# A change to a kernel

A Trainium2 kernel in raw Bass. Each change is traced through the code before it is run; then its result is given, and at the end why.

## The inputs

From the reference program:

~~~python
D_MODEL = 1024
BATCH = 1
SEQ = 256
DEPTH = 1
D_CONV = D_MODEL
CONV_WIDTH = 3
N_HEADS = 16
HEAD_DIM = 64
D_ATTN = N_HEADS * HEAD_DIM
ATTN_PATTERNS = ((128, 1), (512, 4), (2048, 16))
QB = 128
IN_COLS = 4 * D_CONV + 4 * D_ATTN + 2 * D_MODEL
EPS = 1e-6
DEPTH_2 = 2
N_MEM = 256
MAIN_W = 3 * D_MODEL // 4
N_HEADS_2 = MAIN_W // HEAD_DIM
MEM_HEADS = 4
MEM_W = D_MODEL - MAIN_W
MEM_HEAD_DIM = MEM_W // MEM_HEADS
MIX_W = MAIN_W + MEM_W
NSA_KV_HEADS = 1
NSA_KV_W = NSA_KV_HEADS * HEAD_DIM
CMP_LEN = 32
CMP_STRIDE = 16
CMP_HIDDEN = 4 * HEAD_DIM
SLC_BLOCK = 64
SLC_TOPK = 16
WINDOW = 512
NSA_Q_CHUNK = 64
FORCE_SCORE = 1.0e4
MOBA_BLOCK = 256
MOBA_TOPK = 3
MOBA_Q_CHUNK = 8
REL_BUCKETS = 32
REL_MAX_DIST = 128
D_FF = 2816
CONV_W = 3
N_A = DEPTH_2 // 2
N_B = DEPTH_2 - N_A
ALPHA = (2.0 * DEPTH_2) ** 0.25
BETA = (8.0 * DEPTH_2) ** -0.25
LN_EPS = 1e-5
NEG_INF = -1e30
TINY = 1e-30
A_IN = sum(A_IN_SIZES)
B_IN_SIZES = (MAIN_W, MEM_W)
B_IN = sum(B_IN_SIZES)
def setup_inputs(seed=0):
    out = dict(first_inputs(seed))
    for name, value in second_inputs(seed + 1).items():
        if name != "x":
            out[name + "_2"] = value
    return out
def setup_inputs(seed=0):
    import zlib
    import numpy as np
    out = dict(_drawn_inputs(seed))
    spreads = {}
    factors = {'norm_g': 3.77,
     'b_merge': 8.0,
     'final_g': 2.834,
     'a_cmp_pe_k_2': 8.0,
     'a_cmp_w1_k_2': 3.04,
     'a_cmp_w2_k_2': 3.168,
     'a_cmp_pe_v_2': 5.93,
     'a_w_mem_kv_2': 2.859,
     'b_w_mem_kv_2': 2.878,
     'ffn_conv_b_2': 8.0}
    for name, (base, spread) in spreads.items():
        noise = np.random.default_rng([zlib.crc32(name.encode()), seed]).standard_normal(out[name].shape)
        drawn = base * np.exp(spread * noise) if base else spread * noise
        out[name] = jnp.asarray(drawn.astype(out[name].dtype))
    for name, factor in factors.items():
        out[name] = (out[name] * factor).astype(out[name].dtype)
    return out
~~~

## The kernel

This version passes the check below. Parts that the changes do not touch are left out, as marked.

~~~python
from contextlib import ExitStack
import numpy as np
import concourse.bass as bass
from concourse import mybir
F32 = mybir.dt.float32
F32R = mybir.dt.float32r
BF16 = mybir.dt.bfloat16
ALU = mybir.AluOpType
ACT = mybir.ActivationFunctionType
AX = mybir.AxisListType
P = 128
T = 256
NT = T // P
D = 1024
KT = D // P
DH = 64
PAIRS1 = 8
PAIRS2 = 6
NCMP = 15
# ... lines 20 to 24 left out
TINY = 1e-30
# ... lines 26 to 29 left out
CAUSAL = P + T
# ... lines 31 to 49 left out
FILL_BLOCK = (6, 7, 8, 9)
PAIR_BANK = (5, 6, 4, 7, 6, 6, 6, 6, 6, 6)
# ... lines 52 to 57 left out
def pair_at(n):
    return B_CMP + n
# ... lines 60 to 68 left out
    before = b - RING
# ... lines 70 to 83 left out
    earlier = len(range(home_of(b), B_DEEP, RING)) if home_of(b) < RING else 0
# ... lines 85 to 87 left out
class Chain:
    def __init__(self, engine, sem, per=0):
        self.engine, self.sem, self.per, self.n, self.i = engine, sem, per, 0, 0
    def begin(self, i, owed=0):
        self.i, self.n = i, -owed
    def link(self, instruction):
        self.n += 1
        instruction.then_inc(self.sem, 1)
        self.engine.wait_ge(self.sem, self.i * self.per + self.n if self.per else self.n)
    def end(self, owed=0):
        assert self.n == self.per - owed, self.n
def build_program(nc, a):
    ctx = ExitStack()
    with ctx:
        def sb(name, shape, dt=F32):
            return ctx.enter_context(nc.sbuf_tensor("sb_" + name, shape, dt))
# ... lines 104 to 106 left out
        bank = [two_banks[n // 2][:, n % 2 * 512:(n % 2 + 1) * 512] for n in range(4)]
# ... lines 108 to 128 left out
        qall = gates[:, 1]
# ... lines 130 to 138 left out
        vc = [sb("vc", [P, DH])]
        g_nsa = sb("g_nsa", [P, NT, 36])
# ... lines 141 to 144 left out
        w2 = sb("w2", [P, 2, 2, DH])
        pe_kv = sb("pe_kv", [P, 2, 16])
        sc = sb("sc", [P, 2, 2, 512])
        pr = sb("pr", [P, 2, 2, 512])
# ... lines 149 to 155 stand in the diff
        rden = sb("rden", [P, 12])
        rg = sb("rg", [P, 12])
        t_a = sb("t_a", [P, T])
        t_b = sb("t_b", [P, T])
        t_c = sb("t_c", [P, T])
        t_dg = sb("t_dg", [P, 4, T])
        t_d, t_e, t_f, t_g = [t_dg[:, n, :] for n in range(4)]
        ident = sb("ident", [P, P])
        zeros = sb("zeros", [P, 512], BF16)
        relb = sb("relb", [33, 2 * PAIRS2])
# ... lines 166 to 172 stand in the diff
        relf = sc[0:2 * PAIRS2, 1, 0, :]
        hid_rows = sc[:, 1, 1, :]
        cmp_w = [a4.rearrange("p a (b c) -> p (a b) c", c=P) for a4 in
                 (pr[:, 1], sc[:, 0], sc[:, 1], memf[:, 0:4, :], memf[:, 4:8, :],
# ... lines 177 to 179 left out
        for n in (2, 3, 0):
            place = slice(n * D + SLOT_SHIFT, (n + 1) * D + SLOT_SHIFT)
            for slots, f in ((wh, flat[0]), (wl, flat[1])):
                slots.append(f[:, place].rearrange("p (k c) -> p k c", c=P))
        prs = [pr, memf[:, :, :].rearrange("p (b h s) t -> p b h (s t)", b=2, h=2)]
# ... lines 185 to 188 left out
        split_h, split_l, used = sem("split_h"), sem("split_l"), sem("used")
# ... lines 190 to 198 left out
        S = {}
        norms = ["n0", "n1", "n2", "n3", "n4", "n5"]
        per_norm = {"sum": 2, "mean": 2, "var": 2, "rstd": 2, "z": 4, "x": 2, "half": 2, "off": 2,
                    "turned": KT, "xf": 6, "xf_act": 2, "xh": KT, "xl": KT}
# ... lines 203 to 217 left out
        for ph in ("p1", "p3", "p5", "pm3", "pm5"):
            for what in ("s", "max", "exp", "prob", "turned", "pt_act", "pt_dve", "o", "oh", "ol"):
# ... lines 220 to 228 left out
        v_pair, prc_clear = sem("v_pair"), sem("prc_clear")
        v_up = [sem("v1_up"), sem("v2_up")]
        cmp_in = sem("cmp_in")
        for what in ("blk", "hid_up", "hid_out", "hid_in", "hid", "w2", "cmp", "q", "gate", "gate_in",
                     "fill", "parts", "rg", "prob_pool", "prob_last"):
            S["p3", what] = sem(f"p3_{what}")
# ... lines 235 to 239 left out
        def s384(t):
            return slice(0, P) if t == 0 else slice(P, CAUSAL)
        @block.sync
        def _(sp):
# ... lines 244 to 300 left out
            for n in range(2):
                cols = slice(n * 512, (n + 1) * 512)
# ... lines 303 to 306 left out
        def _(pool):
            chain = Chain(pool, pch)
            pool.memset(half[:, :], -0.5).then_inc(set_up, 1)
            chain.link(pool.memset(ident[:, :], 0.0))
            pool.affine_select(out=ident[:, :], in_=ident[:, :], compare_op=ALU.not_equal, fill=1.0,
# ... lines 312 to 315 left out
            def rstd(nm, t, eps):
                norm_wait(pool, nm, "var", t + 1)
                chain.link(pool.tensor_scalar(st[:, 8 + t:9 + t], st[:, 6 + t:7 + t], 1.0 / D, eps,
                                              ALU.mult, ALU.add))
# ... lines 320 to 332 left out
            pool.wait_ge(used, 2)
            alibi(0)
            def pick_values(i):
                if not isinstance(i, int) or i:
                    pool.wait_ge(S["p1", "o"], i)
                pool.tensor_copy(v_s[:, :, :], v_all[:, :, bass.ds(i * P, P)]).then_inc(v_pair, 1)
# ... lines 339 to 345 stand in the diff
            pool.dma_start(rel_rows, relf[:, :]).then_inc(rel_out, 16)
            with pool.Fori(1, PAIRS1) as i:
                alibi(i)
# ... lines 349 to 358 left out
            relative("p3", 0, 12)
            for t in range(NT):
                rstd("n1", t, EPS_RMS)
# ... lines 362 to 368 stand in the diff
                                   ).then_inc(S["p3", "prob_pool"], 1)
                if i < PAIRS2 - 1:
                    for h in range(2):
                        for t in range(NT):
                            c = 4 + 2 * h + t
                            p = prs[i % 2][:, 1, h, s384(t)]
                            pool.tensor_scalar(p, p, rg[:, c:c + 1], None, ALU.mult
# ... lines 376 to 392 left out
        def _(act):
            chain = Chain(act, ach)
            def make_high(b, more=0, slot=None):
                act.wait_ge(landed[home_of(b)], (loads_of(b) + more) * 16)
                act.activation(wh[slot_of(b) if slot is None else slot][:, :, :], raw[home_of(b)][:, :, :], ACT.Copy).then_inc(split_h, 1)
            def refill(i, b, per=RING):
                if isinstance(i, int):
# ... lines 400 to 402 left out
                    act.wait_ge(used, used_before(b + RING))
                    make_high(b + RING)
                    return
                act.wait_ge(used, i * per + (b + 1))
# ... lines 407 to 417 left out
            def norm_high(nm, g, b):
                shift = [0.0 if b is None else gbt[:, b, k:k + 1] for k in range(KT)]
                for k in range(KT):
                    norm_wait(act, nm, "turned", k // 2 * 2 + 2)
                    if k in (4, 5) and nm not in ("n0", "n3"):
                        norm_wait(act, nm, "xf", 2)
                    act.activation(xh[:, k, :], turned_x(nm, k), ACT.Identity, scale=gbt[:, g, k:k + 1],
                                   bias=shift[k]).then_inc(S[nm, "xh"], 1)
                for k in (6, 7):
                    act.activation(xf[:, k, :], turned_x(nm, k), ACT.Identity, scale=gbt[:, g, k:k + 1],
                                   bias=shift[k]).then_inc(S[nm, "xf_act"], 1)
            def exps(ph, branch, h, causal=True, to=pr):
                for t in range(NT):
# ... lines 431 to 433 left out
                    act.activation(to[:, branch, h, cols], src, ACT.Exp, bias=mx[:, c:c + 1], scale=-1.0,
                                   accum_out=den[:, c:c + 1]).then_inc(S[ph, "exp"], 1)
# ... lines 436 to 442 left out
            def raw_high(k):
# ... lines 444 to 448 left out
                act.activation(xh[:, k, cols], xf[:, k, cols], ACT.Copy).then_inc(S["n0", "xh"], 1)
            act.wait_ge(first_x, 2)
            act.activation(xh[:, 0, 0:P], xf[:, 0, 0:P], ACT.Copy).then_inc(first_x, 1)
# ... lines 452 to 462 left out
            norm_wait(act, "n0", "turned", KT)
# ... lines 464 to 470 left out
            act.activation(t_d[:, :], bank[0][:, 0:T], ACT.Copy).then_inc(spread_s, 1)
            act.wait_ge(consts_in, 16 * 7)
            act.activation(bmh[:, :, :], bm[:, :, :], ACT.Copy, scale=0.5).then_inc(ach, 1)
            chain.n += 1
            act.wait_ge(ach, chain.n)
            def scaled_high(k):
                act.wait_ge(used, k + 1)
                act.wait_ge(p1_xm, k + 1)
                act.activation(xh[:, k, :], xf[:, k, :], ACT.Copy).then_inc(p1_xh, 1)
# ... lines 480 to 488 left out
            def turned_out(i):
                act.wait_ge(S["p1", "turned"], i * 2 + 1)
# ... lines 491 to 496 left out
            def first(i):
                def made(p):
                    act.wait_ge(used, i * PER1 + (B_FIRST + p + 1))
# ... lines 500 to 506 left out
                act.activation(k_s[:, :], bank[1][:, 0:T], ACT.Copy).then_inc(S["p1", "free_act"], 1)
                again(1)
                made(2)
                act.activation(t_a[:, :], bank[2][:, 0:T], ACT.Copy).then_inc(S["p1", "free_act"], 1)
# ... lines 511 to 525 left out
                act.activation(t_c[:, :], bank[2][:, 0:T], ACT.Tanh, scale=0.5).then_inc(S["p1", "tz"], 1)
                again(5)
                made(6)
                act.activation(t_d[:, :], bank[0][:, 0:T], ACT.Tanh, scale=0.5).then_inc(S["p1", "ta"], 1)
# ... lines 530 to 534 left out
                act.activation(gates[:, 0, bass.ds(i, 1), :], bank[1][:, 0:T].unsqueeze(1), ACT.Tanh,
                               scale=0.5, bias=bmh[:, 0, bass.ds(i, 1)]).then_inc(S["p1", "free_act"], 1)
# ... lines 537 to 540 left out
                act.activation(gates[:, 1, bass.ds(i, 1), :], bank[2][:, 0:T].unsqueeze(1), ACT.Tanh,
                               scale=0.5, bias=bmh[:, 1, bass.ds(i, 1)]).then_inc(S["p1", "free_act"], 1)
# ... lines 543 to 547 left out
            def merge(i, buf=0):
                act.wait_ge(S["p2", "m"], i + 1)
                act.activation(mh[:, buf, :], t_c[:, :], ACT.Copy, scale=0.5).then_inc(S["p2", "mh"], 1)
            for j in range(KT // 2):
# ... lines 552 to 560 left out
                if j:
                    act.wait_ge(used, b + 5)
# ... lines 563 to 569 left out
                if j < 2:
                    part = slice(j * KT // 2, (j + 1) * KT // 2)
                    act.activation(memh[:, part, :], memf[:, part, :], ACT.Copy).then_inc(mem_h, 1)
# ... lines 573 to 575 left out
            def memory_keys(b):
                act.wait_ge(used, b + 2)
                for n in range(2):
                    act.activation(km[:, n, :], bank[2 + n][:, 0:T], ACT.Copy).then_inc(kv_free, 1)
# ... lines 580 to 584 left out
            def pt_evac(ph, want, dst, src):
                act.wait_ge(S[ph, "turned"], want)
                act.activation(dst, src, ACT.Copy).then_inc(S[ph, "pt_act"], 1)
            def o_high(ph, i, j, b):
                act.wait_ge(S[ph, "o"], i + 1)
                act.activation(oh[:, bass.ds(j, 1), :], bank[b][:, 0:T].unsqueeze(1), ACT.Copy
# ... lines 591 to 613 left out
            act.wait_ge(used, b + 2)
            act.activation(ks2[0:DH, CMP:], bank[1][0:DH, 0:T], ACT.Copy).then_inc(S["p3", "free_act"], 1)
            act.activation(ks2[DH:P, CMP:], bank[1][0:DH, 0:T], ACT.Copy).then_inc(S["p3", "free_act"], 1)
            act.activation(kw2[0:DH, :], bank[1][DH:P, 0:T], ACT.Copy).then_inc(S["p3", "free_act"], 1)
            act.activation(kw2[DH:P, :], bank[1][DH:P, 0:T], ACT.Copy).then_inc(S["p3", "free_act"], 1)
# ... lines 619 to 621 left out
            act.activation(t_c[:, 72:144], t_c[:, 0:72], ACT.Tanh, scale=0.5).then_inc(S["p3", "free_act"], 1)
            refill(0, b + 3)
            refill(0, pair_at(0))
            refill(0, pair_at(1))
            def queries(i):
                n = QUERY_BLOCK[i]
                act.wait_ge(used, pair_at(n) + 1)
                act.activation(qall[:, i, :], bank[PAIR_BANK[n]][:, 0:T], ACT.Copy, scale=-0.125
                               ).then_inc(S["p3", "q"], 1)
            queries(0)
            refill(0, pair_at(2))
            act.wait_ge(S["p3", "hid_in"], 1)
            act.activation(hid[:, :, :, :], bank[3][:, 0:64].rearrange("p (s h n) -> p s h n", s=2, h=2),
                           ACT.Gelu_apprx_tanh).then_inc(S["p3", "hid"], 1)
            queries(1)
            refill(0, pair_at(3))
# ... lines 638 to 647 stand in the diff
                    exps("p3", br, h, to=prs[i % 2])
            def compressed_exps(i):
                act.wait_ge(S["p3", "max"], i * 12 + 12)
                for h in range(2):
                    for t in range(NT):
                        c = 8 + 2 * h + t
                        act.activation(prc[i % 2][:, t, h, 0:NCMP], scc[:, h, t, 0:NCMP], ACT.Exp,
                                       bias=mx[:, c:c + 1], scale=-1.0, accum_out=den[:, c:c + 1]
# ... lines 656 to 661 left out
            refill(0, pair_at(4))
            act.wait_ge(mem_l, 2)
            def nsa(i):
                def turned(h):
                    pt_evac("p3", i * 5 + h + 1, pt[:, 0, h, 0:CAUSAL], bank[4 + h][:, 0:CAUSAL])
                for h in range(2):
                    turned(h)
                if i + 1 < PAIRS2:
                    branch_exps(i + 1, 0)
                    branch_exps(i + 1, 1)
                    compressed_exps(i + 1)
                else:
# ... lines 674 to 679 stand in the diff
                    act.wait_ge(used, pair_at(9) + 1)
                    act.activation(vm[:, :, :], bank[PAIR_BANK[9]][:, :].rearrange("p (t c) -> p t c", t=NT),
                                   ACT.Copy).then_inc(S["p3", "fill"], 1)
# ... lines 683 to 690 left out
            def ffn(ph, layer, b0):
                def base(i, c):
                    act.activation(t_a[:, :], bank[2 * c][:, 0:T], ACT.Identity,
                                   bias=convf[:, layer, bass.ds(i, 1), 3], scale=convf[:, layer, bass.ds(i, 1), 2]
# ... lines 695 to 698 left out
                def high(i, c):
                    act.wait_ge(S[ph, "m"], i + 1)
                    act.activation(mh[:, c, :], t_c[:, :], ACT.Copy).then_inc(S[ph, "mh"], 1)
                def products(j):
# ... lines 703 to 707 left out
                    act.wait_ge(used, j * 6 + (b + 1))
# ... lines 709 to 714 left out
                    act.wait_ge(used, j * 6 + (b + 3))
# ... lines 716 to 722 left out
                    if not first:
                        act.wait_ge(used, j * 6 + (b + 5))
# ... lines 725 to 738 left out
            act.wait_ge(used, B_VM + 2)
            act.activation(vm[:, :, :], bank[3][:, :].rearrange("p (t c) -> p t c", t=NT), ACT.Copy
                           ).then_inc(kv_free, 1)
            refills(B_MOBA, PAIRS2 - 1)
            act.wait_ge(used, B_QK)
            act.activation(v_both[:, 1, 0:512], bank[6][:, :], ACT.Copy).then_inc(v_up[1], 1)
            refill(0, B_QK - 1)
            def moba(i):
                b = B_QK + 2 * i
                act.wait_ge(used, b + 1)
# ... lines 749 to 751 left out
                act.wait_ge(used, b + 2)
                act.activation(k_s[:, :], bank[1][:, 0:T], ACT.Copy).then_inc(S["p5", "free_act"], 1)
# ... lines 754 to 764 left out
            for n in range(2):
                act.wait_ge(used, b + 1 + n)
# ... lines 767 to 779 left out
            for n in range(2):
                act.wait_ge(S["f1", "m"], FT - 1 + n)
                act.activation(two_banks[n][:, :], gb[:, n, :], ACT.Copy).then_inc(final_rows, 1)
            norm_var("n5", True)
        @block.vector
        def _(dve):
            chain = Chain(dve, dch)
# ... lines 787 to 801 left out
            def norm_x(nm, g, b, between={}):
                def fetch(k):
                    if nm in ("n0", "n3") or k < 4:
                        norm_wait(dve, nm, "xh", k // 2 * 2 + 2)
                    else:
                        norm_wait(dve, nm, "turned", k // 2 * 2 + 2)
# ... lines 808 to 811 left out
                    else:
                        dve.tensor_scalar(xf[:, k, :], ps, gbt[:, g, k:k + 1], gbt[:, b, k:k + 1],
                                          ALU.mult, ALU.add).then_inc(S[nm, "xf"], 1)
# ... lines 815 to 839 left out
            def norm_sum(nm, last_block, alpha, centred, x_from, fill=(), soon=None):
                fill = list(fill)
# ... lines 842 to 871 left out
                dve.wait_ge(used, last_block + 1)
# ... lines 873 to 878 left out
                if nm == "n5":
# ... lines 880 to 886 left out
                    shifted_last(0, slice(0, D)).then_inc(S[nm, "z"], 2)
                    gained_last(1)
                    for n in range(2):
                        shifted_last(1, slice(n * 512, (n + 1) * 512)).then_inc(S[nm, "z"], 1)
                    return
                for t in range(NT):
                    norm_wait(dve, nm, "rstd", t + 1)
                    norm_wait(dve, nm, "mean" if centred else "sum", t + 1)
                    for n in range(2):
                        part = z[:, t, n * 512:(n + 1) * 512]
                        if centred:
                            dve.tensor_scalar(part, part, st[:, 4 + t:5 + t], st[:, 10 + t:11 + t],
                                              ALU.add, ALU.mult).then_inc(S[nm, "z"], 1)
                        else:
                            dve.tensor_scalar(part, part, st[:, 10 + t:11 + t], None,
                                              ALU.mult).then_inc(S[nm, "z"], 1)
# ... lines 903 to 930 left out
            def scale_probs(ph, branch, h, factor, causal=True, p=pr):
                for t in range(NT):
                    c = branch * 4 + h * 2 + t
                    cols = s384(t) if causal else slice(t * T, (t + 1) * T)
                    dve.tensor_scalar(p[:, branch, h, cols], p[:, branch, h, cols],
                                      factor[:, c:c + 1], None, ALU.mult).then_inc(S[ph, "prob"], 1)
# ... lines 937 to 948 left out
            def raw_fetch(k):
                norm_wait(dve, "n0", "turned", k // 2 * 2 + 2)
                fetched(k, slice(0 if k else P, T)).then_inc(S["n0", "xf"], 1)
# ... lines 952 to 955 left out
            def scaled(k):
                norm_wait(dve, "n0", "xl", k + 1)
                dve.tensor_tensor(xf[:, k, :], xf[:, k, :], t_d[:, :], ALU.mult).then_inc(p1_xm, 1)
            def scaled_low(k):
                dve.wait_ge(used, k + 1)
# ... lines 961 to 964 left out
            fetched(0, slice(0, P)).then_inc(first_x, 1)
# ... lines 966 to 1000 left out
            dve.tensor_scalar(v_all[:, 0, :], ysum[0][:, :], st[:, 10:11], None, ALU.mult).then_inc(v_up[0], 1)
# ... lines 1002 to 1007 left out
            def turned_out(i):
                dve.wait_ge(S["p1", "turned"], i * 2 + 2)
                dve.tensor_copy(pt[:, 0, 1, 0:CAUSAL], bank[6][:, 0:CAUSAL]).then_inc(S["p1", "pt_dve"], 1)
            def attended(i):
                dve.wait_ge(S["p1", "o"], i + 1)
                dve.wait_ge(S["p1", "free_dve"], i * 4 + 9)
                dve.scalar_tensor_tensor(out=t_g[:, :], in0=bank[7][:, 0:T], scalar=0.5, in1=t_g[:, :],
                                         op0=ALU.mult, op1=ALU.mult).then_inc(S["p1", "ya"], 1)
# ... lines 1016 to 1019 left out
            def first(i):
                def made(p):
                    dve.wait_ge(used, i * PER1 + (B_FIRST + p + 1))
# ... lines 1023 to 1063 left out
                dve.scalar_tensor_tensor(out=t_f[:, :], in0=t_c[:, :], scalar=1.0, in1=bank[2][:, 0:T],
                                         op0=ALU.add, op1=ALU.mult).then_inc(S["p1", "free_dve"], 1)
                dve.wait_ge(S["p1", "free_dve"], i * 4 + 8)
                dve.scalar_tensor_tensor(out=t_e[:, :], in0=t_f[:, :], scalar=0.5, in1=t_b[:, :],
                                         op0=ALU.mult, op1=ALU.mult).then_inc(S["p1", "yc"], 1)
# ... lines 1069 to 1071 left out
                dve.scalar_tensor_tensor(out=t_g[:, :], in0=t_d[:, :], scalar=1.0, in1=bank[0][:, 0:T],
                                         op0=ALU.add, op1=ALU.mult).then_inc(S["p1", "free_dve"], 1)
# ... lines 1074 to 1089 left out
            def part_c(i, b, c):
                dve.wait_ge(used, b)
# ... lines 1092 to 1096 left out
            def part_a(i, b, c):
                dve.wait_ge(used, b)
# ... lines 1099 to 1106 left out
            def part_low(i, c):
                dve.wait_ge(S["p2", "mh"], i + 1)
                dve.scalar_tensor_tensor(out=ml[:, c, :], in0=t_c[:, :], scalar=0.5, in1=mh[:, c, :].bitcast(F32),
                                         op0=ALU.mult, op1=ALU.subtract).then_inc(S["p2", "ml"], 1)
# ... lines 1111 to 1144 left out
            def memory_probs(ph, j, between=None):
                dve.wait_ge(S[ph, "exp"], 4 * j + 4)
                chain.link(dve.reciprocal(rden[:, 0:4], den[:, 0:4]))
                for h in range(2):
                    scale_probs(ph, 0, h, rden, causal=False)
                    if h == 0 and between is not None:
                        between()
            def finish(ph, r0):
                def transposed(j):
                    dve.wait_ge(S[ph, "turned"], 2 * j + 2)
                    dve.tensor_copy(pt[:, 0, 1, :], bank[3][:, :]).then_inc(S[ph, "pt_dve"], 1)
                def residual(n):
                    if ph != "pm3":
                        tail_step("n3", n)
                    elif n in (1, 2):
# ... lines 1160 to 1181 left out
            for n in range(2):
                dve.memset(prc[n][:, :, :, :], 0.0).then_inc(prc_clear, 1)
            b = B_NSA
            dve.wait_ge(used, b + 1)
            dve.wait_ge(set_up, 7)
            for s in range(2):
                for par in range(2):
                    src = bank[0][s * DH:(s + 1) * DH, 0:T].rearrange("p (n l) -> p l n", l=16)
                    for lo in range(2):
                        dst = blk[par * DH:(par + 1) * DH, s, 8 * lo:8 * lo + 8, 0:NCMP]
                        taps = pe_kv[par * DH:(par + 1) * DH, s, 8 * lo:8 * lo + 8].unsqueeze(2)
                        ins = dve.tensor_tensor(dst, src[:, par:16:2, lo:lo + NCMP],
                                                taps.to_broadcast([DH, 8, NCMP]), ALU.add)
# ... lines 1195 to 1199 left out
            dve.wait_ge(used, b + 4)
            vg = bank[2][:, :].rearrange("p (t c) -> p t c", t=NT)
            dve.tensor_copy(t_c[:, 0:72].rearrange("p (t g) -> p t g", t=NT), vg[:, :, P:P + 36]
                            ).then_inc(S["p3", "gate_in"], 1)
            dve.tensor_copy(v_s[:, :, :], vg[:, :, 0:P]).then_inc(S["p3", "free_dve"], 1)
            refill(0, b + 3)
# ... lines 1206 to 1216 stand in the diff
                    for h in range(2):
                        dve.wait_ge(S["p3", "s"], i * 4 + (2 * br + h + 1))
                        score_min("p3", br, h, bank[2 * br + h], NO_KEY, CMP if br == 0 else 0)
                if between is not None:
                    between()
                for h in range(2):
                    for t in range(NT):
                        c = 8 + 2 * h + t
                        first_key = (P if t == 0 else 0) + CMP_LEN - 1
                        last_at = BIASW - 1 - (first_key + CMP_STRIDE * (NCMP - 1))
                        dve.tensor_tensor_reduce(
# ... lines 1228 to 1256 stand in the diff
                        p = prs[i % 2][:, 1, h, s384(t)]
                        dve.tensor_scalar(p, p, rg[:, c:c + 1], None, ALU.mult).then_inc(S["p3", "prob_last"], 1)
            refill(0, pair_at(0))
            refill(0, pair_at(1))
            dve.wait_ge(S["p3", "hid_up"], 1)
            dve.tensor_copy(hid_rows, bank[3][:, :]).then_inc(S["p3", "hid_out"], 1)
# ... lines 1263 to 1268 stand in the diff
                selected(0, h)
            other_factors(0)
            refill(0, pair_at(4))
            def nsa(i):
                def window_out(h):
                    dve.wait_ge(S["p3", "turned"], i * 5 + h + 4)
                    dve.tensor_copy(pt[:, 1, h, 0:CAUSAL], bank[4 + h][:, 0:CAUSAL]
# ... lines 1276 to 1284 stand in the diff
                        for h in range(2):
                            window_out(h)
                    branch_mins(i + 1, both_windows if early else None)
# ... lines 1288 to 1299 left out
                else:
                    memory_softmax("pm3", 0)
                    for h in range(2):
# ... lines 1303 to 1310 stand in the diff
                    o_low("p3", i, i, 7)
            for i in range(PAIRS2):
                nsa(i)
# ... lines 1314 to 1317 left out
            def ffn(ph, layer, b0, nm):
                cf = Chain(dve, dchf[layer], 1)
                def taps(i, c):
                    cf.begin(i)
                    dve.wait_ge(S[ph, "base"], i + 1)
                    cf.link(dve.scalar_tensor_tensor(out=t_a[:, 1:T], in0=bank[2 * c][:, 0:T - 1],
                                                     scalar=convf[:, layer, bass.ds(i, 1), 1], in1=t_a[:, 1:T],
                                                     op0=ALU.mult, op1=ALU.add))
                    dve.scalar_tensor_tensor(out=t_a[:, 2:T], in0=bank[2 * c][:, 0:T - 2],
                                             scalar=convf[:, layer, bass.ds(i, 1), 0], in1=t_a[:, 2:T],
                                             op0=ALU.mult, op1=ALU.add).then_inc(S[ph, "free_a"], 1)
                    cf.end()
                def gated(i, b, c):
                    dve.wait_ge(used, b)
                    dve.wait_ge(S[ph, "g"], i + 1)
                    dve.tensor_tensor(t_c[:, :], bank[2 * c + 1][:, 0:T], t_b[:, :], ALU.mult
                                      ).then_inc(S[ph, "m"], 1)
                def gated_low(i, c):
                    dve.wait_ge(S[ph, "mh"], i + 1)
                    low(ml[:, c, :], t_c[:, :], mh[:, c, :].bitcast(F32), S[ph, "ml"])
# ... lines 1338 to 1372 left out
            dve.wait_ge(used, B_QK)
# ... lines 1374 to 1377 left out
            def moba(i):
                b = B_QK + 2 * i
                refill(0, b)
                if i:
                    dve.wait_ge(S["p5", "turned"], 2 * i)
                    dve.tensor_copy(pt[:, 0, 1, 0:CAUSAL], bank[6][:, 0:CAUSAL]).then_inc(S["p5", "pt_dve"], 1)
# ... lines 1384 to 1398 left out
            dve.wait_ge(S["p5", "turned"], 2 * PAIRS2)
            dve.tensor_copy(pt[:, 0, 1, 0:CAUSAL], bank[6][:, 0:CAUSAL]).then_inc(S["p5", "pt_dve"], 1)
# ... lines 1401 to 1410 left out
        def _(pe):
            def stationary(slot, out, mov_h, mov_l, k0=0, k1=KT, split=0, made=None):
# ... lines 1413 to 1422 left out
                if k1 == KT:
                    last.then_inc(used, 1)
            def two_stationary(b, nm):
# ... lines 1426 to 1432 left out
                for k in range(KT):
                    x_ready(nm)(k)
                    for n in range(2):
                        last = pe.matmul(bank[n][:, 0:T], wh[slot_of(b + n)][:, k, :], xl[:, k, :],
                                         start=False, stop=k == KT - 1)
                        if k == KT - 1:
                            last.then_inc(used, 1)
            def wide(slot, part, bk, sh, sl, tiles=(0, 1)):
# ... lines 1441 to 1450 left out
                if tiles[-1] == NT - 1:
                    last.then_inc(used, 1)
            def x_rows(nm, slot, parts, out, n_first=False):
# ... lines 1454 to 1465 left out
                last.then_inc(used, 1)
# ... lines 1467 to 1484 left out
            def row(slot, th, tl, start, stop, bank7_read=None):
                for t in range(NT):
                    last = row_tile(slot, th, tl, t, start, stop, bank7_read)
                last.then_inc(used, 1)
            def last_rows(b, first, second, half, first_made=(), second_made=()):
# ... lines 1490 to 1497 left out
                row_tile(slot_of(b), *first, 1, False, False).then_inc(used, 1)
                row_tile(slot_of(b + 1), *second, 1, False, True, bank_full=half).then_inc(used, 1)
# ... lines 1500 to 1505 left out
            def turn_x(nm, t):
                for k in range(KT):
# ... lines 1508 to 1510 left out
                    if t == NT - 1:
                        ins.then_inc(S[nm, "turned"], 1)
# ... lines 1513 to 1538 left out
            def turn_raw(t):
                pe.wait_ge(x_in[t], 16)
                for k in range(KT):
                    ins = pe.transpose(turned_x("n0", k)[:, t * P:(t + 1) * P], x_tok[:, t, k * P:(k + 1) * P],
                                       ident[:, :])
                    if t == NT - 1:
                        ins.then_inc(S["n0", "turned"], 1)
# ... lines 1546 to 1549 left out
            def value_rows(k):
# ... lines 1551 to 1575 left out
                last.then_inc(used, 1)
# ... lines 1577 to 1591 left out
            def turn(i):
                for h in range(2):
                    pe.wait_ge(S["p1", "prob"], i * 4 + (2 * h + 2))
                    turn_p(bank[5 + h], pr[:, 0, h, :], S["p1", "turned"])
            def attend(i):
                pe.wait_ge(S["p1", "pt_act"], i + 1)
                pe.wait_ge(S["p1", "pt_dve"], i + 1)
                pe.wait_ge(v_pair, i + 1)
                pv(0, lambda t: v_s[:, t, 0:DH], pt[:, 0, 0, :], True, True)
                pv(1, lambda t: v_s[:, t, DH:P], pt[:, 0, 1, :], True, True).then_inc(S["p1", "o"], 1)
# ... lines 1602 to 1689 left out
            def pair_block(n):
                ready(pair_at(n) + 1)
                bk = bank[PAIR_BANK[n]]
                if n >= 8:
                    wide(slot_of(pair_at(n)), n - 8, bk, memh, meml)
                else:
                    stationary(slot_of(pair_at(n)), bk[:, 0:T], xm, xml, split=P if n > 2 else 0)
# ... lines 1697 to 1706 left out
            for hf in range(2):
                pe.matmul(bank[3][0:DH, 128:144], w2[:, 0, hf, :], hid[:, 0, hf, :],
                          start=hf == 0, stop=hf == 1)
            for hf in range(2):
                last = pe.matmul(bank[3][0:16, 192:256], hid[:, 1, hf, :], w2[:, 1, hf, :],
                                 start=hf == 0, stop=hf == 1)
            last.then_inc(S["p3", "w2"], 1)
# ... lines 1714 to 1720 stand in the diff
                if i:
                    pe.wait_ge(S["p3", "max"], 12 * i)
                for br, keys in enumerate((ks2, kw2)):
                    scores(bank[2 * br:2 * br + 2], q, keys, S["p3", "s"], 0 if br else CMP)
            def pair_turn(i, br):
                for h in range(2):
                    if br and i == PAIRS2 - 1:
                        pe.wait_ge(S["p3", "prob_last"], 2 * h + 2)
                    elif br:
                        pe.wait_ge(S["p3", "prob_pool"], i * 5 + (2 * h + 3))
                    else:
                        pe.wait_ge(S["p3", "prob"], i * 4 + (2 * h + 2))
                    turn_p(bank[4 + h], prs[i % 2][:, br, h, :], S["p3", "turned"])
            pair_scores(0)
            pair_block(3)
            def memory_scores(ph, j):
                for t in range(NT):
                    for h in range(2):
                        r = slice(h * DH, (h + 1) * DH)
                        last = pe.matmul(bank[h][:, t * T:(t + 1) * T],
                                         qall[r, PAIRS2 + j, t * P:(t + 1) * P], km[r, j, :],
# ... lines 1742 to 1744 left out
            def nsa(i):
                if i + 1 < PAIRS2:
                    pair_scores(i + 1)
                else:
                    pe.wait_ge(S["p3", "max"], 12 * PAIRS2)
                    pe.wait_ge(S["p3", "fill"], 1)
# ... lines 1751 to 1754 left out
                elif i < 5:
                    pe.wait_ge(S["p3", "fill"], i - 2)
                pair_block(i + 4)
# ... lines 1758 to 1769 stand in the diff
                else:
# ... lines 1771 to 1782 stand in the diff
            def memory_turn(ph, j):
                for h in range(2):
                    pe.wait_ge(S[ph, "prob"], 4 * j + 2 * h + 2)
                    for kk in range(NT):
                        for t in range(NT):
                            last = pe.transpose(bank[2 + h][:, (kk * NT + t) * P:(kk * NT + t + 1) * P],
                                                pr[:, 0, h, t * T + kk * P:t * T + (kk + 1) * P], ident[:, :])
                    last.then_inc(S[ph, "turned"], 1)
            def memory_out(ph, j):
                for h in range(2):
                    pe.wait_ge(S[ph, "pt_act"], j + 1)
                    if h == 1:
                        pe.wait_ge(S[ph, "pt_dve"], j + 1)
                    for kk in range(NT):
                        last = pe.matmul(bank[2][h * DH:(h + 1) * DH, 0:T],
                                         vm[:, kk, j * P + h * DH:j * P + (h + 1) * DH],
# ... lines 1799 to 1821 left out
            pe.wait_ge(S["p3", "fill"], 3)
# ... lines 1823 to 1850 left out
            def moba_turn(i):
                for h in range(2):
                    pe.wait_ge(S["p5", "prob"], i * 4 + (2 * h + 2))
                    turn_p(bank[5 + h], pr[:, 0, h, :], S["p5", "turned"])
            def moba_out(i):
                pe.wait_ge(S["p5", "pt_act"], i + 1)
                pe.wait_ge(S["p5", "pt_dve"], i + 1)
# ... lines 1858 to 1897 left out
def _stream(v):
# ... lines 1899 to 1937 left out
    fill = [_columns(aw, qm), _columns(aw, qm + P)] + wide(kv_a[:, T:2 * T])
    for n in range(PAIR_BLOCKS):
        add(fill[FILL_BLOCK.index(n)] if n in FILL_BLOCK else _columns(aw, QUERY_BLOCK.index(n) * P))
# ... lines 1941 to 2032 left out
~~~

## The check

Each version is built for the chip and then run in the instruction-level simulator with its race detector on. The run must end, and the outputs must be finite and agree with the reference within bounds. A version can fail by a data race, a semaphore race, a deadlock, NaN or inf, wrong values, a read of memory that it has not written, or a refusal by the build. The simulator fills memory that was never written with NaN and refuses most reads of bytes that still belong to an earlier tile.

## Change 1, to the kernel above

~~~diff
--- before.py
+++ after.py
@@ -149,7 +149,7 @@
         pt = sb("pt", [P, 2, 2, 512])
         scc = sb("scc", [P, 2, NT, 16])
         prc = [sb(f"prc{n}", [P, NT, 2, 32]) for n in range(2)]
-        ptc = sb("ptc", [P, T])
+        ptc = sb("ptc", [P, P])
         mx = sb("mx", [P, 12])
         den = sb("den", [P, 12])
         deng = sb("deng", [P, 12])
@@ -166,7 +166,7 @@
         convw = sb("convw", [P, KT, 4])
         convf = sb("convf", [P, 2, FT, 4])
         half = sb("half", [P, 1])
-        vc.append(sb("vc1", [P, DH]))
+        vc += [sb(f"vc{n}", [P, DH]) for n in range(1, 4)]
         groups = sb("groups", [P, 16])
         xf = pt[:, :, :, :].rearrange("p b a (s t) -> p (b a s) t", s=2)
         onehot = sc[0:33, 0, 0, :]
@@ -339,7 +339,7 @@
             pool.wait_ge(v_up[0], 2)
             pick_values(0)
             load_gb(a["final_g"], None)
-            for tile in (*vc, ptc):
+            for tile in vc:
                 pool.memset(tile[:, :], 0.0).then_inc(prc_clear, 1)
             pool.memset(blk[:, :, :, :], 0.0).then_inc(set_up, 1)
             pool.wait_ge(rel_sb, 1)
@@ -362,7 +362,7 @@
             for i in range(PAIRS2):
                 if i + 1 < PAIRS2:
                     relative("p3", i + 1, 12)
-                pool.wait_ge(S["p3", "rg"], 2 * i + 2)
+                pool.wait_ge(S["p3", "rg"], 1 * (i + 1))
                 p = prc[i % 2][:, :, :, 0:NCMP]
                 factors = rg[:, 8:12].rearrange("p (h t) -> p t h", h=2).unsqueeze(3)
                 pool.tensor_tensor(p, p, factors.to_broadcast([P, NT, 2, NCMP]), ALU.mult
@@ -638,10 +638,15 @@
             act.wait_ge(S["p3", "w2"], 1)
             act.activation(ks2[0:DH, 0:CMP], bank[3][0:DH, 128:144], ACT.Copy).then_inc(S["p3", "cmp"], 1)
             act.activation(ks2[DH:P, 0:CMP], bank[3][0:DH, 128:144], ACT.Copy).then_inc(S["p3", "cmp"], 1)
-            act.wait_ge(prc_clear, 5)
-            for h in range(2):
-                act.activation(vc[h][32 * h:32 * h + 16, :], bank[3][0:16, 192:256], ACT.Copy
+            act.wait_ge(prc_clear, 6)
+            for n in range(4):
+                act.activation(vc[n][32 * n:32 * n + 16, :], bank[3][0:16, 192:256], ACT.Copy
                                ).then_inc(S["p3", "cmp"], 1)
+            def memory_queries(j):
+                n = FILL_BLOCK[j]
+                act.wait_ge(used, pair_at(n) + 1)
+                act.activation(qall[:, PAIRS2 + j, :], bank[PAIR_BANK[n]][:, 0:T], ACT.Copy, scale=-0.125
+                               ).then_inc(S["p3", "fill"], 1)
             def branch_exps(i, br, heads=(0, 1)):
                 for h in heads:
                     act.wait_ge(S["p3", "max"], i * 12 + (br * 4 + 2 * h + 2))
@@ -674,6 +679,8 @@
                     memory_exps("pm3", 0)
                 if i + 4 < PAIRS2:
                     queries(i + 4)
+                elif i < 4:
+                    memory_queries(i - 2)
                 if i + 5 < PAIR_BLOCKS:
                     refill(0, pair_at(i + 5))
                 if i == PAIRS2 - 1:
@@ -1206,11 +1213,6 @@
             dve.wait_ge(S["p3", "free_act"], 5)
             dve.tensor_scalar(g_nsa[:, :, :], t_c[:, 72:144].rearrange("p (t g) -> p t g", t=NT), 0.5, 0.5,
                               ALU.mult, ALU.add).then_inc(S["p3", "gate"], 1)
-            def filler(i):
-                n = FILL_BLOCK[i]
-                dve.wait_ge(used, pair_at(n) + 1)
-                dve.tensor_scalar(qall[:, PAIRS2 + i, :], bank[PAIR_BANK[n]][:, 0:T], -0.125, None, ALU.mult
-                                  ).then_inc(S["p3", "fill"], 1)
             def branch_mins(i, between=None):
                 dve.wait_ge(S["p3", "bias_in"], i * 16 + 16)
                 for br in range(2):
@@ -1228,29 +1230,25 @@
                             scc[:, h, t, 0:NCMP], bank[h][:, (CMP + P) * t:(CMP + P) * t + NCMP],
                             bias[:, h, last_at:BIASW - first_key:CMP_STRIDE][:, ::-1],
                             1.0, NO_KEY, ALU.add, ALU.min, mx[:, c:c + 1]).then_inc(S["p3", "max"], 1)
-            def gate_of(i, branches):
-                return g_nsa[:, :, i * 6:i * 6 + 6].rearrange("p t (h r) -> p r h t", r=3)[:, branches]
             def selected_factors(i):
                 dve.wait_ge(S["p3", "exp"], i * 12 + 4)
                 chain.link(dve.reciprocal(rden[:, 0:4], den[:, 0:4]))
-                dve.tensor_tensor(rg[:, 0:4].rearrange("p (h t) -> p h t", h=2),
-                                  rden[:, 0:4].rearrange("p (h t) -> p h t", h=2),
-                                  gate_of(i, 1), ALU.mult).then_inc(S["p3", "rg"], 1)
             def other_factors(i):
                 dve.wait_ge(S["p3", "exp"], i * 12 + 12)
-                chain.link(dve.tensor_scalar(deng[:, 4:12], den[:, 4:12], TINY, None, ALU.max))
-                chain.link(dve.reciprocal(rden[:, 4:12], deng[:, 4:12]))
+                chain.link(dve.scalar_tensor_tensor(out=deng[:, 4:12], in0=den[:, 4:12], scalar=TINY,
+                                                    in1=over_gate[:, i, :], op0=ALU.max, op1=ALU.mult))
                 if i:
                     dve.wait_ge(S["p3", "prob_pool"], 5 * i)
-                dve.tensor_tensor(rg[:, 4:12].rearrange("p (r h t) -> p r h t", r=2, h=2),
-                                  rden[:, 4:12].rearrange("p (r h t) -> p r h t", r=2, h=2),
-                                  gate_of(i, slice(2, None, -2)), ALU.mult).then_inc(S["p3", "rg"], 1)
+                dve.reciprocal(rg[:, 4:12], deng[:, 4:12]).then_inc(S["p3", "rg"], 1)
             def selected(i, h):
-                if h == 0:
-                    dve.wait_ge(S["p3", "rg"], 2 * i + 1)
-                scale_probs("p3", 0, h, rg, p=prs[i % 2])
+                for t in range(NT):
+                    c = h * 2 + t
+                    g = i * 6 + 3 * h + 1
+                    p = prs[i % 2][:, 0, h, s384(t)]
+                    dve.tensor_scalar(p, p, rden[:, c:c + 1], g_nsa[:, t, g:g + 1], ALU.mult, ALU.mult
+                                      ).then_inc(S["p3", "prob"], 1)
             def windowed(i):
-                dve.wait_ge(S["p3", "rg"], 2 * i + 2)
+                dve.wait_ge(S["p3", "rg"], 1 * (i + 1))
                 for h in range(2):
                     for t in range(NT):
                         c = 4 + 2 * h + t
@@ -1263,6 +1261,14 @@
             refill(0, pair_at(2))
             refill(0, pair_at(3))
             dve.wait_ge(S["p3", "gate"], 1)
+            over_gate = t_c[:, 144:192].rearrange("p (i c) -> p i c", i=PAIRS2)
+            for r in range(2):
+                dve.tensor_scalar(over_gate[:, :, 4 * r:4 * r + 4].rearrange("p i (h t) -> p i h t", h=2),
+                                  g_nsa[:, :, :].rearrange("p t (i h r) -> p r i h t", h=2, r=3)[:, 2 - 2 * r],
+                                  TINY, None, ALU.max).then_inc(S["p3", "gate"], 1)
+            dve.wait_ge(S["p3", "gate"], 3)
+            dve.reciprocal(t_c[:, 144:192], t_c[:, 144:192]).then_inc(S["p3", "gate"], 1)
+            dve.wait_ge(S["p3", "gate"], 4)
             branch_mins(0)
             selected_factors(0)
             for h in range(2):
@@ -1276,9 +1282,7 @@
                                     ).then_inc(S["p3", "pt_dve"], 1)
                 def compressed_out():
                     dve.wait_ge(S["p3", "turned"], i * 5 + 5)
-                    for t in range(NT):
-                        dve.tensor_copy(ptc[0:32 + NCMP, t * P:(t + 1) * P], bank[4 + t][0:32 + NCMP, CAUSAL:]
-                                        ).then_inc(S["p3", "pt_dve"], 1)
+                    dve.tensor_copy(ptc[:, :], bank[4][:, CAUSAL:]).then_inc(S["p3", "pt_dve"], 1)
                 if i + 1 < PAIRS2:
                     early = i in (0, 4)
                     def both_windows():
@@ -1303,8 +1307,6 @@
                         window_out(h)
                     compressed_out()
                     memory_probs("pm3", 0, lambda: o_low("p3", i, i, 7))
-                if i in (2, 3):
-                    filler(i - 2)
                 if i + 5 < PAIR_BLOCKS:
                     refill(0, pair_at(i + 5))
                 if i < PAIRS2 - 1:
@@ -1714,7 +1716,7 @@
             pair_block(2)
             pe.wait_ge(fa, 5)
             pe.wait_ge(fd, 1)
-            pe.wait_ge(S["p3", "cmp"], 4)
+            pe.wait_ge(S["p3", "cmp"], 2)
             def pair_scores(i):
                 q = qall[:, i, :]
                 pe.wait_ge(S["p3", "q"], i + 1)
@@ -1758,12 +1760,9 @@
                 pe.wait_ge(S["p3", "pt_act"], i * 2 + 2)
                 pe.wait_ge(S["p3", "prob_pool"], i * 5 + 1)
                 if i:
-                    pe.wait_ge(S["p3", "pt_dve"], i * 4)
-                for t in range(NT):
-                    last = pe.transpose(bank[4 + t][0:32 + NCMP, CAUSAL:],
-                                        prc[i % 2][:, t, :, :].rearrange("p h n -> p (h n)")[:, 0:32 + NCMP],
-                                        ident[:, :])
-                last.then_inc(S["p3", "turned"], 1)
+                    pe.wait_ge(S["p3", "pt_dve"], i * 3)
+                pe.transpose(bank[4][:, CAUSAL:], prc[i % 2][:, :, :, :].rearrange("p t h n -> p (t h n)"),
+                             ident[:, :]).then_inc(S["p3", "turned"], 1)
                 pair_turn(i, 1)
                 if i == 0:
                     pe.wait_ge(S["p3", "q"], 4)
@@ -1771,12 +1770,16 @@
                     pe.wait_ge(S["p3", "ol"], i)
                 for h in range(2):
                     pv(h, lambda t: v_s[:, t, 0:DH], pt[:, 0, h, :], True, False)
-                pe.wait_ge(S["p3", "pt_dve"], i * 4 + 2)
+                pe.wait_ge(S["p3", "pt_dve"], i * 3 + 2)
                 for h in range(2):
                     pv(h, lambda t: v_s[:, t, DH:P], pt[:, 1, h, :], False, False)
-                pe.wait_ge(S["p3", "pt_dve"], i * 4 + 4)
-                for h in range(2):
-                    last = pe.matmul(bank[7][h * DH:(h + 1) * DH, 0:T], vc[h][:, :], ptc[:, :], start=False, stop=True)
+                pe.wait_ge(S["p3", "pt_dve"], i * 3 + 3)
+                if i == 0:
+                    pe.wait_ge(S["p3", "cmp"], 6)
+                for t in range(NT):
+                    for h in range(2):
+                        last = pe.matmul(bank[7][h * DH:(h + 1) * DH, t * P:(t + 1) * P], vc[2 * t + h][:, :],
+                                         ptc[:, :], start=False, stop=True)
                 last.then_inc(S["p3", "o"], 1)
             for i in range(PAIRS2):
                 nsa(i)
~~~

### Trace

1. The diff in order, without judgement.
   - `ptc` becomes `[P, P]`.
   - `vc` grows to four tiles, and Pool clears `vc` but not `ptc`.
   - Pool's `rg` wait becomes `i + 1`.
   - ACT waits `prc_clear` 6 and fills `vc[0..3]` from `bank[3][0:16, 192:256]`. `memory_queries` is new on ACT and replaces DVE's `filler` (`qall`, bank 6, `fill`).
   - DVE factors: `gate_of` goes, `over_gate` lives in `t_c[:, 144:192]`, `rg` counts one per pair, and `selected` takes two pointer scalars.
   - `compressed_out` becomes one copy from bank 4, and `pt_dve` counts three per pair.
   - PE: the first `cmp` wait drops from 4 to 2, a `cmp` 6 wait appears before the compressed product, there is one 128x128 transpose, and four matmuls go into bank 7.

2. Do the `ptc` bytes exist before they are read? `dve.tensor_copy(ptc[:, :], bank[4][:, CAUSAL:])` has CAUSAL = 384, so it takes 128 columns on 128 partitions and fills the whole tile. The source is a transpose of `prc` viewed as `(t h n)`, 2*2*32 = 128 columns, all cleared by the DVE memsets. No unwritten byte remains.

3. Is the block product right? Partition 64t + 32h + n of `ptc` holds the probability of tile t, head h, key n. `vc[2t+h]` is nonzero only on rows 32(2t+h) to +15. For t=1, h=0 that is `vc[2]`, rows 64 to 79, and the output is columns 128:256 of partitions 0:64 in bank 7. Key 15 meets a zero `prc` column. Start partitions 0, 32, 64 and 96 are quadrant starts. The values agree.

4. `prc_clear`: Pool gives 4 and DVE gives 2, total 6. The printed wait asks for 6, so it requires every clear.

5. `rg`: `other_factors(i)` alone increments it, so after pair 0 it is 1 and after pair 5 it is 6. Pool and `windowed` ask for i+1: 1, 3 (i=2), 6. The write of `rg[:, 4:12]` stands behind `prob_pool` 5i, which is past Pool's reads of pair i-1. `selected` reads `rden[:, 0:4]` after `chain.link`, which waits for the reciprocal. That also answers the Trainium skill's VectorE warning that a same-engine read after a write needs a semaphore.

6. The gate algebra: `deng = max(den, TINY) * over_gate`, whose reciprocal is gate/den. Can it overflow? At gate 0, `over_gate` is 1e30 and den is at most a few hundred, giving about 1e32, finite. At den 0 with gate 1, `rg` is 1e30 and the products are with zero. Column order: r=0 takes gate 2 (window) into 4:8 and r=1 takes gate 0 into 8:12, as the removed `slice(2, None, -2)` did. `selected` uses g = 6i+3h+1. Both pointer scalars are fp32.

7. `over_gate` life: the gate semaphore goes 1, then 3, then 4, with waits on 3 and 4 around the reciprocal. `t_c[:, 144:192]` must survive to pair 5. No printed line inside the NSA phase writes `t_c` beyond column 144; some helper bodies are left out, so nothing is concluded against it.

8. `memory_queries`: on ACT i=0,1 run `queries(4)`, `queries(5)`; i=2,3 run j=0,1; i=4 runs neither. Blocks 6 and 7 both use bank 6. PE asks `fill` i-2 before `pair_block(i + 4)`: at i=3 it asks 1 before block 7, and at i=4 it asks 2 before block 8. The vm copy makes 3. Is there a cycle? At i=2, PE issues scores of pair 3 first and then block 6, and ACT needs the exps of pair 3 and then block 6, so the two advance in the same order. The `qall` writes come after `max` waits, well past DVE's earlier gate work.

9. `pt_dve`: two window copies plus one compressed copy make 3 per pair. PE asks 3i+2 and 3i+3, and at i=5 it asks 17 and 18, which equals the total. Does `pair_turn(i, 0)` overwrite bank 4 during DVE's copy? PE had already waited for 3(i-1)+3 before pair i-1's compressed product, so it does not. `turned` still counts 5: two, one, two.

10. The `cmp` waits remain. ACT's increments come in this order: two `ks2` copies from `bank[3][0:DH, 128:144]` (1, 2), then `act.wait_ge(prc_clear, 6)`, then four `vc` copies reading `bank[3][0:16, 192:256]` (3 to 6). The old PE wait of 4 covered both the key copies and the last read of bank 3. The new one, `pe.wait_ge(S["p3", "cmp"], 2)`, covers only the key copies. Who protects bank 3 afterwards?

11. PE next runs `pair_scores(0)`. Its waits are `q` 1, met by `queries(0)`, which ACT issues before the copies; the `max` wait is under `if i:` and is skipped. It then loops `for br, keys in enumerate((ks2, kw2))`. With br=0 it writes banks 0 and 1. With br=1 it calls `scores(bank[2:4], ...)`, so head 1's window scores go into bank 3. With offset 0, by `s384`, tile 1 occupies columns 128:384 on all partitions, which includes partitions 0:16, columns 192:256, the very bytes ACT reads for `vc`.

12. Could another wait order them? The lines before are `pair_block(2)`, `fa` 5 and `fd` 1. The definition of `fa` is not printed, but the printed `S["p3", "free_act"]` increments all belong to the `ks2`, `kw2` and gate work ahead of the `cmp` copies. `pair_block(2)` depends on refills that ACT issues before the copies. `scores` has its body left out; its arguments give a semaphore to increment, and nothing points to a `cmp` wait. The `cmp` 6 wait at `if i == 0` comes after these writes. So the four ACT reads and the PE writes are unordered.

13. Does the hardware tolerate it? The Trainium skill's PSUM page says that a TensorE write and a ScalarE read of one bank and quadrant together raise a collision and are not arbitrated. Even a late read would return scores in place of compressed values. After `cmp` reaches 2, ACT must still finish four copies, while PE has only the first branch's scores ahead of bank 3.

14. Weighing: the counts, layouts and algebra close. The uncovered place is the lowered `cmp` threshold, which lets window scores of pair 0 overwrite bank 3 while ACT is still copying `vc` from it. It is present on the first trip, before any output, so a race detector would be expected to report it ahead of wrong values. The forecast is a data race on PSUM bank 3.

Verdict before the run: it fails with a data race (chance of passing: 9 in 100).

### Result

The version failed with a data race.

~~~text
PsumBankConflict: PSUM bank conflict (core 0): PE WRITE(banks1) and the earlier Activation READ(banks1) both use PSUM bank 3, partitions 0-31, and nothing orders them: the earlier instruction is Activation instruction #292 and engine PE is only synchronized with Activation instructions through #288.
Prior Instruction I-995 : ACT Activation out=[dt.float32@sb_vc3_set+6144:[[64, 16], [1, 64]]] in=[dt.float32@banks1_set+704:[[1024, 16], [1, 64]], 0, 1, 0] func=ActivationFunctionType.Copy  update:S[p3_cmp]++1
Current Instruction I-5374 :  PE Matmult out=[dt.float32@banks1_set+512:[[1024, 128], [1, 128]]] in=[dt.float32@sb_kw2_set+16384:[[256, 64], [1, 128]], dt.float32@sb_gates_set+264192:[[4096, 64], [1, 128]]] start_tensor_calc=True stop_tensor_calc=True tile_size=(64, 128) tile_position=(64, 0) 
~~~

## Trying a fix

Steps 10 to 12 found it. Activation #288 is the second `ks2` copy and #292 the `vc[3]` copy, reading bank 3 at 704 = 512 + 192. The PE write at 512 is head 1's tile 0 `kw2` score, after only `cmp` 2; that branch must await `cmp` 6.

~~~diff
--- before.py
+++ after.py
@@ -1724,4 +1724,6 @@
                     pe.wait_ge(S["p3", "max"], 12 * i)
                 for br, keys in enumerate((ks2, kw2)):
+                    if br and i == 0:
+                        pe.wait_ge(S["p3", "cmp"], 6)
                     scores(bank[2 * br:2 * br + 2], q, keys, S["p3", "s"], 0 if br else CMP)
             def pair_turn(i, br):
~~~

All four `vc` reads finish before PE touches bank 3, while the first branch still needs only the two `ks2` copies and writes banks 0 and 1. The copies wait for `w2` and `prc_clear` 6, neither of which needs pair 0's scores, so no cycle appears. Counts and space stay as they were, and the later wait for 6 is harmless. The remaining risk is a fault in the new gate or `fill` code that the early stop hid. Chance of passing: 85 in 100.

The patched version stopped with an error in the simulator.

~~~text
RuntimeError: I-5474: start=False matmul into ysum1 outside an open accumulation group in that PSUM bank (none started, already stopped, or the data belongs to another group): missing start=True?
~~~

### A second try, on top of the first

The first fault is gone: no bank conflict is reported, and an error that the early stop hid now shows. I-5474 is a `start=False` matmul into `ysum1` outside an open group. The name's allocation is left out, so that it holds `bank[7]` is likely, not certain. Each head's `pv` calls open its group and leave it open. Before the change one full-width matmul per head then ended it with `stop=True`. Change 1 splits that product over `t` but puts `stop=True` on all four, so a head's tile 0 matmul closes the group and its tile 1 matmul, into the other 128 columns of the same bank and partitions, comes with `start=False` after the stop. The repair must stop each head only at its last tile; `start=True` there would discard the sums.

~~~diff
--- before.py
+++ after.py
@@ -1782,5 +1782,5 @@
                     for h in range(2):
                         last = pe.matmul(bank[7][h * DH:(h + 1) * DH, t * P:(t + 1) * P], vc[2 * t + h][:, :],
-                                         ptc[:, :], start=False, stop=True)
+                                         ptc[:, :], start=False, stop=t == NT - 1)
                 last.then_inc(S["p3", "o"], 1)
             for i in range(PAIRS2):
~~~

Both heads' groups stay open through tile 0 and close at tile 1, so every `start=False` matmul meets an open group and adds to the sums. The `o` increment still sits on the last matmul, and no count or space total moves. The risk is the closing matmul's span of only columns 128:256, should the simulator track stops by column, and any later fault in the gate or `fill` code. The message speaks of the bank, which favours a pass. Chance of passing: 85 in 100.

The patched version passed the check.

The pass confirms that the race and the stop error are gone in the simulator; the patched version was not run on a chip. Waiting for `cmp` 6 cures the race and keeps the first branch's overlap, though head 0's window scores into bank 2 wait too. The later `if i == 0:` wait is now redundant. The second cause leans on the left-out body of `pv` without saying so. The `stop` line was not run alone.

## Why change 1 failed

The deciding rule is in the first message and on the PSUM page of the Trainium skill: two engines in one bank and quadrant must be ordered, even at disjoint columns. Before the change the wait for `cmp` 4 counted every read of bank 3 by ACT's `cmp` copies. By that page an overlap on a chip raises an error and colliding reads mostly return wrong data, so the kernel could give wrong values on a chip (not run).

The second fault has its own rule, given by the second message: for these matmuls the simulator takes `start=False` only inside an open accumulation group of that bank. Before the change one matmul per head, over all of `0:T`, both added the compressed product and ended the group, so nothing followed a stop on that head's partitions. The PSUM page says that the last-matmul flag has no observable effect on trn2, so this fault is one of the simulator's group rule and the `stop` line by itself only satisfies the check, while the missing order on bank 3 is one that a chip would meet.

The trace in hindsight. The forecast of a data race on bank 3 was right, and steps 10, 11 and 13 decided it. Step 11 singles out tile 1, "columns 128:384", as the overlapping bytes; the reported pair is an earlier matmul on other columns of the bank, where the bank rule of step 13 applies. Step 13's "only the first branch's scores ahead of bank 3" passes over head 0's window scores into bank 2; the forecast does not rest on it. Steps 11 and 12 leaned on the left-out body of `scores`, and step 12 also on the left-out definition of `fa`; the message settles that nothing in them orders the pair.

The trace missed the second fault: step 3 checked the rows and columns of the split product but not its `start` and `stop` flags, and step 14 then held that the layouts and counts close. The pass of the patched version, which keeps the new factors, `over_gate` and the `t_c` storage, supports what steps 2 to 9 say of values and order in the simulator.

To carry over. When a change lowers a semaphore threshold and moves the rest of the wait later, list every access the old count covered, reads of a PSUM bank included, and check that, before the later wait, no other engine makes any access, read or write, to a bank and quadrant of a counted PSUM access, or a conflicting access to the bytes of a counted SBUF access, unless another wait orders it. When it splits the last matmul of an accumulation group over columns of the same bank and partitions, let only the last piece carry `stop`.
